# A change to a kernel

A Trainium2 kernel in Tile for eight cores. Each change is traced through the code before it is run; then its result is given, and at the end why.

## The inputs

From the reference program:

~~~python
D_MODEL = 1024
BATCH = 1
SEQ = 256
DEPTH = 1
NORM_EPS = 1e-5
ATT_HEAD_DIM = 128
ATT_HEADS_PER_GROUP = 4
DILATED_GROUPS = ((128, 1), (512, 4), (2048, 16))
N_ATT_GROUPS = len(DILATED_GROUPS)
N_ATT_HEADS = N_ATT_GROUPS * ATT_HEADS_PER_GROUP
ATT_OUT_WIDTH = ATT_HEADS_PER_GROUP * ATT_HEAD_DIM
REL_BUCKETS = 32
REL_MAX_DIST = 2048
RET_HEADS = 4
RET_DK = 128
RET_DV = 256
RET_CHUNK = 128
ROPE_BASE = 10000.0
PROJ_SPLITS = (
    N_ATT_HEADS * ATT_HEAD_DIM, N_ATT_HEADS * ATT_HEAD_DIM, N_ATT_HEADS * ATT_HEAD_DIM,
    RET_HEADS * RET_DK, RET_HEADS * RET_DK,
    RET_HEADS * RET_DV, RET_HEADS * RET_DV,
    D_MODEL, D_MODEL,
)
PROJ_WIDTH = sum(PROJ_SPLITS)
PROJ_OFFSETS = tuple(int(v) for v in np.cumsum(PROJ_SPLITS)[:-1])
N_EXPERTS = 32
TOP_K = 4
D_EXPERT = 1024
SWIGLU_LIMIT = 7.0
SWIGLU_ALPHA = 1.702
MOE_BLOCK = 256
kernel_name = "hybrid_dilated_retention_moe_block"
_drawn_inputs = setup_float32
def setup_float32(seed: int = 0) -> dict:
    key = jax.random.key(0)
    ks = jax.random.split(key, 16)
    D = D_MODEL
    nrm = jax.random.normal
    ret_w = RET_HEADS * RET_DV
    return {
        "x": nrm(ks[0], (BATCH, SEQ, D), jnp.float32),
        "norm_mix_g": 1.0 + 0.02 * nrm(ks[1], (DEPTH, D), jnp.float32),
        "w_in": nrm(ks[2], (DEPTH, D, PROJ_WIDTH), jnp.float32) * D ** -0.5,
        "rel_bias": 0.5 * nrm(ks[3], (REL_BUCKETS, N_ATT_HEADS), jnp.float32),
        "w_att_branch": nrm(ks[4], (DEPTH, ATT_OUT_WIDTH, D), jnp.float32) * ATT_OUT_WIDTH ** -0.5,
        "w_ret_branch": nrm(ks[5], (DEPTH, ret_w, D), jnp.float32) * ret_w ** -0.5,
        "w_out": nrm(ks[6], (DEPTH, D, D), jnp.float32) * D ** -0.5,
        "norm_ffn_g": 1.0 + 0.02 * nrm(ks[7], (DEPTH, D), jnp.float32),
        "w_router": nrm(ks[8], (DEPTH, D, N_EXPERTS), jnp.float32) * D ** -0.5,
        "b_router": 0.01 * nrm(ks[9], (DEPTH, N_EXPERTS), jnp.float32),
        "w1": nrm(ks[10], (DEPTH, N_EXPERTS, D, 2 * D_EXPERT), jnp.float32) * D ** -0.5,
        "b1": 0.01 * nrm(ks[11], (DEPTH, N_EXPERTS, 2 * D_EXPERT), jnp.float32),
        "w2": nrm(ks[12], (DEPTH, N_EXPERTS, D_EXPERT, D), jnp.float32) * D_EXPERT ** -0.5,
        "b2": 0.01 * nrm(ks[13], (DEPTH, N_EXPERTS, D), jnp.float32),
        "norm_final_g": 1.0 + 0.02 * nrm(ks[14], (D,), jnp.float32),
    }
def setup_float32(seed=0):
    import zlib
    import numpy as np
    out = dict(_drawn_inputs(seed))
    spreads = {}
    factors = {'b1': 8.0, 'b2': 8.0, 'norm_final_g': 2.874}
    for name, (base, spread) in spreads.items():
        noise = np.random.default_rng([zlib.crc32(name.encode()), seed]).standard_normal(out[name].shape)
        drawn = base * np.exp(spread * noise) if base else spread * noise
        out[name] = jnp.asarray(drawn.astype(out[name].dtype))
    for name, factor in factors.items():
        out[name] = (out[name] * factor).astype(out[name].dtype)
    return out
def setup_inputs():
    return {k: jnp.asarray(v).astype(jnp.bfloat16) for k, v in setup_float32(0).items()}
~~~

## The kernel

This version passes the check below. Parts that the changes do not touch are left out, as marked.

~~~python
import math
from contextlib import ExitStack
import ml_dtypes
import numpy as np
import concourse.bass as bass
import concourse.tile as tile
from concourse import mybir
from concourse.libnrt import PhysicalAddress
from concourse.replica_groups import get_dma_mask_from_physical, logical_to_physical_core_id
F32 = mybir.dt.float32
BF = mybir.dt.bfloat16
ALU = mybir.AluOpType
ACTF = mybir.ActivationFunctionType
AX = mybir.AxisListType
GROUPS = [list(range(8))]
CORES = ("core_a", "core_b", "hbm")
CAP = 64
NA, NB = 5, 4
DEPTH = 4
EPS = 1e-5
def input_shard_spec():
    return {
        "w1": (None, CORES, None, None),
        "b1": (None, CORES, None),
        "w2": (None, CORES, None, None),
        "b2": (None, CORES, None),
    }
def _t5_bucket(d):
    d_f = np.maximum(d, 1).astype(np.float32)
    large = 16 + (np.log(d_f / np.float32(16)) / np.float32(math.log(2048 / 16)) * np.float32(16)).astype(np.int32)
    large = np.minimum(large, 31)
    return np.where(d < 16, d, large)
def _constants():
    n = np.arange(384)
    dist = 255 - n
# ... lines 36 to 47 left out
def kernel(tc, ins, outs):
# ... lines 49 to 54 left out
    u_dram = nc.dram_tensor("u_scratch", [3, 384], BF)
# ... lines 56 to 58 left out
    V, S, G, T = nc.vector, nc.scalar, nc.gpsimd, nc.tensor
    NOSYNC = mybir.DependencyInfo(mybir.DependencyClass.NoSync, mybir.DependencyReason.DATA)
    SYNC = mybir.DependencyInfo(mybir.DependencyClass.Sync, mybir.DependencyReason.SCHED_ONLY)
    with ExitStack() as outer:
        keep = outer.enter_context(tc.tile_pool(name="keep", bufs=1))
        ring_a = outer.enter_context(tc.tile_pool(name="ring_a", bufs=NA))
        left = ExitStack()
        right = ExitStack()
        p0 = outer.enter_context(tc.tile_pool(name="p0", bufs=1))
        p1 = left.enter_context(tc.tile_pool(name="p1", bufs=1))
        pj = right.enter_context(tc.tile_pool(name="pj", bufs=1, side="right"))
        work = right.enter_context(tc.tile_pool(name="work", bufs=1, side="right"))
        xt = p1.tile([128, 2, 1024], BF, name="xt")
        xv = x_d[0].rearrange("(t p) d -> p t d", p=128)
        nc.sync.dma_start(out=xt[:], in_=xv)
        pid = nc.partition_id()
        odd = pid % 2
        j = pid // 2
        wdmas = []
        def chain(d):
            if len(wdmas) >= DEPTH:
                tc.add_manual_dep(d.ins, wdmas[-DEPTH].ins.name, SYNC, reason="stream depth")
            wdmas.append(d)
        def wdma(out_ap, in_ap, **kw):
            chain(nc.sync.dma_start(out=out_ap, in_=in_ap, **kw))
        grow = pj.tile([1, 1024], BF, name="grow")
        S.dma_start(out=grow[:], in_=ins["norm_mix_g"][0:1, :])
        onehot = pj.tile([35, 384], BF, name="onehot")
        S.dma_start(out=onehot[:], in_=c_onehot[:, :])
        rel3 = pj.tile([35, 3], BF, name="rel3")
        rv4 = ins["rel_bias"].rearrange("b (g h) -> b g h", g=3)
        G.dma_start(out=rel3[0:32, :].unsqueeze(2), in_=rv4[:, :, bass.ds(j, 1)])
        lgt = pj.tile([128, 1], F32, name="lgt")
        G.dma_start(out=lgt[:], in_=c_lg[:, bass.ds(j, 1)].partition_broadcast(128))
        vec = pj.tile([72, 128], BF, name="vec")
        G.dma_start(out=vec[64:72, :], in_=ins["norm_ffn_g"][0].rearrange("(k p) -> k p", p=128))
        G.dma_start(out=vec[0:64, :], in_=ins["b1"][0].rearrange("e (m p) -> (e m) p", p=128))
        wr = p1.tile([128, 32], BF, name="wr")
        G.dma_start(out=wr[:], in_=ins["w_router"][0][bass.ds(pid * 128, 128), :])
        wrk = pj.tile([128, 8, 32], BF, name="wrk")
        G.dma_start(out=wrk[:], in_=ins["w_router"][0].rearrange("(p k) n -> p k n", k=8))
        gk = pj.tile([128, 8], BF, name="gk")
        G.dma_start(out=gk[:], in_=ins["norm_ffn_g"][0].rearrange("(p k) -> p k", k=8))
        rope = pj.tile([128, 2, 2, 64], F32, name="rope")
        G.dma_start(out=rope[:], in_=c_rope[:, :, :].rearrange("(t p) s f -> p t s f", p=128), cond=(odd == 1))
        win = pj.tile([128, 8, 1152], BF, name="win")
        wv = w_in.rearrange("(k p) n -> p k n", p=128)
        par = j % 2
        pair_off = par * 1024 + (j // 2) * 256
        for b, ro in enumerate((0, 5632, 6656)):
            dst = win[:, :, b * 256 : (b + 1) * 256]
            if b == 0:
                nc.sync.dma_start(out=dst, in_=wv[:, :, bass.ds(pair_off, 256)], cond=(odd == 0))
            else:
                off = b * 1536 + pair_off + odd * (ro - b * 1536) + odd * j * 256 - odd * pair_off
                wdma(dst, wv[:, :, bass.ds(off, 256)])
        for b in range(3):
            nc.sync.dma_start(
                out=win[:, :, 768 + b * 128 : 768 + (b + 1) * 128],
                in_=wv[:, :, bass.ds(b * 1536 + 512 + j * 128, 128)],
                cond=(odd == 0),
            )
        for i in range(2):
            nc.sync.dma_start(
                out=win[:, :, i * 128 : (i + 1) * 128],
                in_=wv[:, :, bass.ds(4608 + 512 * i + j * 128, 128)],
                cond=(odd == 1),
            )
        wg = pj.tile([128, 8, 256], BF, name="wg")
        for i in range(2):
            wdma(
                wg[:, :, i * 128 : (i + 1) * 128], wv[:, :, bass.ds(7680 + 1024 * i + pid * 128, 128)]
            )
        wba = pj.tile([128, 1024], BF, name="wba")
        wbr = pj.tile([128, 2, 1024], BF, name="wbr")
        nc.sync.dma_start(out=wba[:], in_=ins["w_att_branch"][0][bass.ds(j * 128, 128), :], cond=(odd == 0))
        nc.sync.dma_start(
            out=wbr[:],
            in_=ins["w_ret_branch"][0][bass.ds(j * 256, 256), :].rearrange("(a p) n -> p a n", p=128),
            cond=(odd == 1),
        )
        wout = p1.tile([128, 8, 128], BF, name="wout")
        wor = pj.tile([128, 1024], BF, name="wor")
        wdma(wor[:], ins["w_out"][0][bass.ds(pid * 128, 128), :])
        wdma(wout[:], ins["w_out"][0].rearrange("(k p) n -> p k n", p=128)[:, :, bass.ds(pid * 128, 128)])
        xo = p1.tile([128, 2, 128], BF, name="xo")
        br = p1.tile([128, 32], BF, name="br")
        b2t = keep.tile([4, 1024], BF, name="b2t")
        gfin = keep.tile([128, 128], BF, name="gfin")
        wtiles = []
        rings = [ring_a]
        def load_w(n):
            e, r = divmod(n, 3)
            t = rings[-1].tile([128, 8192], BF, name="wt", tag="wt")
            if r < 2:
                v = t[:].rearrange("p (k h n) -> p k h n", k=8, h=2)
                src = w1[e].rearrange("(k p) (h n) -> p k h n", p=128, h=2)
                for kk in range(4):
                    k2 = slice(2 * kk, 2 * kk + 2)
                    for h in range(2):
                        wdma(v[:, k2, h, :], src[:, k2, h, r * 512 : (r + 1) * 512])
            else:
                v = t[:].rearrange("p (k n) -> p k n", k=8)
                src = w2[e].rearrange("(k p) n -> p k n", p=128)
                if e < 3:
                    for kk in range(8):
                        wdma(v[:, kk, :], src[:, kk, :])
                else:
                    for q in range(4):
                        f = slice(q * 256, (q + 1) * 256)
# ... lines 169 to 171 left out
        ident = keep.tile([128, 128], BF, name="ident")
        anti = pj.tile([128, 128], BF, name="anti")
        ltri = p1.tile([128, 128], BF, name="ltri")
        identf = keep.tile([128, 128], F32, name="identf")
        ones = keep.tile([128, 128], BF, name="ones")
# ... lines 177 to 179 left out
        mhalf = keep.tile([128, 2], F32, name="mhalf")
        V.memset(mhalf[:], -0.5)
        lnscale = pj.tile([128, 1], F32, name="lnscale")
        V.memset(lnscale[:], float(-0.5 * math.log(128.0)))
        warm = pj.tile([128, 1], F32, name="warm")
        S.activation(warm[:], lnscale[:], ACTF.Exp)
        vpid = nc.vector.partition_id()
        def rsqrt_eps(dst, mean):
            V.tensor_scalar(dst, mean, EPS, None, ALU.add)
            return G.tensor_tensor(dst, dst, mhalf[:], ALU.pow)
        outer_cc = ExitStack()
        gT = keep.tile([4, 2, 128], BF, name="gT")
        PgT = keep.tile([128, 2, 256], BF, name="PgT")
        xg = keep.tile([128, 8, 4 * CAP], BF, name="xg")
        vecT = keep.tile([128, 72], F32, name="vecT")
        pos = keep.tile([128, 2, 4], F32, name="pos")
        go = keep.tile([128, 2, 4], F32, name="go")
        gob = keep.tile([128, 2, 4], BF, name="gob")
        P = keep.tile([128, 2, 4, CAP], BF, name="P")
        count = keep.tile([128, 1], mybir.dt.int32, name="count")
        x2o = keep.tile([128, 2, 128], F32, name="x2o")
        iota64 = p1.tile([128, CAP], F32, name="iota64")
        with tc.psum_pool(name="ps", bufs=1) as ps:
            ssq = pj.tile([128, 2], F32, name="ssq")
            h = pj.tile([128, 2, 1024], BF, name="h")
            pay1 = p0.tile([128, 8, 256], F32, name="pay1")
            got1 = p0.tile([128, 8, 256], F32, name="got1")
            xgm = pay1[:].rearrange("p (t a) f -> p t (a f)", t=2)
            hl = pj.tile([128, 2, 1024], BF, name="hl")
            junk = hl[:, 0, :]
            gBs = []
            for hh in range(2):
                gb = ps.tile([128, 512], F32, name="gB", tag="a", bufs=3)
# ... lines 213 to 222 left out
            rs1 = pj.tile([128, 2], F32, name="rs1")
# ... lines 224 to 226 left out
            tpv = ps.tile([128, 72], BF, name="tpv", tag="tp", bufs=2)
            T.transpose(tpv[:], vec[:], ident[:72, :72])
            V.tensor_copy(vecT[:], tpv[:])
            hT = pj.tile([128, 8, 256], BF, name="hT")
            for k in range(8):
                tp = ps.tile([128, 2, 128], BF, name="tp", tag="tp", bufs=2)
# ... lines 233 to 235 left out
                if k % 2 == 0:
                    S.copy(hT[:, k, :], tpf)
                else:
                    V.tensor_copy(hT[:, k, :], tpf)
            G.affine_select(anti[:], ones[:], [[1, 128]], ALU.is_equal, 0.0, base=-127, channel_multiplier=1)
            V.tensor_copy(rel3[32:35, :], ident[32:35, 32:35])
            vpar = (vpid // 2) % 2
            relp = pj.tile([35, 3], BF, name="relp")
            V.tensor_copy(relp[:, 0:1], rel3[:, bass.ds(vpar * 2, 1)])
            V.tensor_copy(relp[:, 1:2], rel3[:, 1:2])
            V.tensor_copy(relp[:, 2:3], rel3[:, bass.ds(2 - vpar * 2, 1)])
            ups = ps.tile([3, 384], F32, name="ups", tag="a", bufs=3)
            T.matmul(ups[:], relp[:], onehot[:], start=True, stop=True)
            ub = pj.tile([3, 384], BF, name="ub")
            V.tensor_copy(ub[:], ups[:])
            G.dma_start(out=u_dram[:, :], in_=ub[:])
            tz = pj.tile([128, 3, 256], BF, name="tz")
            G.dma_start(out=tz[:], in_=bass.AP(u_dram, 0, [[1, 128], [384, 3], [1, 256]]), cond=(odd == 0))
            ij = got1[:, 0:2, :]
            G.iota(ij, [[-128, 2], [1, 256]], base=0, channel_multiplier=-1, allow_small_or_imprecise_dtypes=True)
            dec = pj.tile([128, 2, 256], F32, name="dec")
            S.activation(dec[:], ij, ACTF.Exp, bias=lnscale[:], scale=lgt[:])
            G.affine_select(dec[:], dec[:], [[-128, 2], [1, 256]], ALU.is_ge, 0.0, base=0, channel_multiplier=-1)
            G.affine_select(ltri[:], ones[:], [[1, 128]], ALU.is_gt, 0.0, base=0, channel_multiplier=-1)
            G.iota(iota64[:], [[1, CAP]], base=0, channel_multiplier=0, allow_small_or_imprecise_dtypes=True)
            V.tensor_copy(xo[:], xt[:, :, bass.ds(vpid * 128, 128)])
            G.dma_start(out=br[:], in_=ins["b_router"][0:1, :].partition_broadcast(128))
            G.dma_start(out=b2t[:], in_=ins["b2"][0])
            G.dma_start(
                out=gfin[:],
                in_=ins["norm_final_g"]
                .rearrange("(a d) -> a d", a=1)[:, bass.ds(pid * 128, 128)]
                .partition_broadcast(128),
            )
            for n in range(NA):
                load_w(n)
            weff = p1.tile([128, 32], F32, name="weff")
            xoT = p1.tile([128, 256], F32, name="xoT")
            wrf = p1.tile([128, 32], F32, name="wrf")
            sgate = pj.tile([128, 2, 256], F32, name="sgate")
            def side_work(q):
                gwr = q.tile([128, 8, 32], F32, name="gwr")
                V.tensor_tensor(gwr[:], wrk[:], gk[:].unsqueeze(2).to_broadcast([128, 8, 32]), ALU.mult)
                ghl = q.tile([128, 8, 2, 32], BF, name="ghl")
                V.tensor_copy(ghl[:, :, 0, :], gwr[:])
                V.tensor_tensor(ghl[:, :, 1, :], gwr[:], ghl[:, :, 0, :], ALU.subtract)
                worT = q.tile([128, 8, 128], BF, name="worT")
                for k2 in range(4):
                    tp = ps.tile([128, 2, 128], BF, name="tpw", tag="tp", bufs=2)
                    for i in range(2):
                        T.transpose(tp[:, i, :], wor[:].rearrange("p (n k) -> p k n", k=8)[:, 2 * k2 + i, :], ident[:])
                    S.copy(worT[:, 2 * k2 : 2 * k2 + 2, :], tp[:])
                pwe = ps.tile([128, 64], F32, name="pwe", tag="a", bufs=3)
                for k in range(8):
                    T.matmul(
                        pwe[:], worT[:, k, :], ghl[:, k, :, :].rearrange("p a n -> p (a n)"), start=k == 0, stop=k == 7
                    )
                V.tensor_copy(weff[:], pwe[:, 0:32])
                V.tensor_tensor(weff[:], weff[:], pwe[:, 32:64], ALU.add)
                tp = ps.tile([128, 2, 128], BF, name="tpx", tag="tp", bufs=2)
                for t in range(2):
                    T.transpose(tp[:, t, :], xo[:, t, :], ident[:])
                V.tensor_copy(xoT[:], tp[:].rearrange("p t q -> p (t q)"))
                gfo = q.tile([128, 1], F32, name="gfo")
                V.tensor_copy(gfo[:], vecT[:, bass.ds(vpid + 64, 1)])
                V.tensor_scalar(wrf[:], wr[:], gfo[:], None, ALU.mult)
                for i in range(2):
                    pp = ps.tile([128, 256], F32, name="pg", tag="a", bufs=3)
                    for k in range(8):
                        T.matmul(pp[:], wg[:, k, i * 128 : (i + 1) * 128], hT[:, k, :], start=k == 0, stop=k == 7)
                    S.activation(sgate[:, i, :], pp[:], ACTF.Tanh, scale=0.5)
                V.tensor_scalar(sgate[:], sgate[:], 0.5, 0.5, ALU.mult, ALU.add)
            got2 = p0.tile([128, 8, 256], BF, name="got2")
            pay3 = p0.tile([128, 194], F32, name="pay3")
            got3 = p0.tile([128, 8, 194], F32, name="got3")
            qgot = p0.tile([128, 768], BF, name="qgot")
            qown = pj.tile([128, 1536], BF, name="qown")
            cc = outer_cc.enter_context(
                tc.collective(replica_groups=GROUPS, shared_outs=[got1[:], got2[:], got3[:], qgot[:]], sems=4)
            )
            with tc.If(odd == 0) as role0:
                for a in range(2):
                    for half in range(2):
                        slot = (1 - vpar) if half else vpar
                        pp = ps.tile([128, 256], F32, name="pp", tag="a", bufs=3)
                        for k in range(8):
                            c0 = a * 256 + half * 128
                            T.matmul(pp[:], win[:, k, c0 : c0 + 128], hT[:, k, :], start=k == 0, stop=k == 7)
                        V.tensor_scalar(
                            qown[:, bass.ds(slot * 768 + a * 256, 256)], pp[:], 1.0 if a else 128**-0.5, None, ALU.mult
                        )
                for t in range(2):
                    pp = ps.tile([128, 256], F32, name="pp", tag="a", bufs=3)
                    for k in range(8):
                        T.matmul(
                            pp[:], hT[:, k, t * 128 : (t + 1) * 128], win[:, k, 512:768], start=k == 0, stop=k == 7
                        )
                    for half in range(2):
                        slot = (1 - vpar) if half else vpar
                        V.tensor_copy(
                            qown[:, bass.ds(slot * 768 + 512 + t * 128, 128)], pp[:, half * 128 : (half + 1) * 128]
                        )
            with role0.Else():
                V.memset(qown[:, 768:1536], 0.0)
            for arm in tc.SwitchCoreId([mybir.EngineType.Pool]):
                r = arm.logical % 8
                phys = logical_to_physical_core_id(arm.logical - r + (r ^ 2))
                target = PhysicalAddress.from_phys(phys)
                cc.remote_dma(
                    qgot[:],
                    qown[:, 768:1536],
                    remote_sem=cc.sems[3],
                    pid=target.pnc,
                    routing_id=target.rid,
                    dma_engine_mask=get_dma_mask_from_physical(arm.pa.phys, phys),
                )
            cc.wait_inc(cc.sems[3], 16, acquire=[qgot[:]])
            def retention(q):
                hlT = win[:, :, 768:1024]
                for t in range(2):
                    V.scalar_tensor_tensor(
                        hl[:, t, :], xgm[:, t, :], rs1[:, t : t + 1], h[:, t, :], ALU.mult, ALU.subtract
                    )
                rqk = ps.tile([128, 2, 256], F32, name="rqk", tag="b")
                for t in range(2):
                    for k in range(8):
                        T.matmul(
                            rqk[:, t, :],
                            hT[:, k, t * 128 : (t + 1) * 128],
                            win[:, k, 0:256],
                            start=t == 0 and k == 0,
# ... lines 367 to 369 left out
                for k in range(8):
                    tp = ps.tile([128, 2, 128], BF, name="tpl", tag="tp", bufs=2)
                    for t in range(2):
                        T.transpose(tp[:, t, :], hl[:, t, k * 128 : (k + 1) * 128], ident[:])
                    if k % 2 == 0:
                        S.copy(hlT[:, k, :], tp[:].rearrange("p t q -> p (t q)"))
                    else:
                        V.tensor_copy(hlT[:, k, :], tp[:].rearrange("p t q -> p (t q)"))
                for t in range(2):
# ... lines 379 to 388 left out
                qkr = q.tile([128, 2, 2, 64, 2], F32, name="qkr")
                cosb, sinb = rope[:, :, 0, :], rope[:, :, 1, :]
                for s in range(2):
                    t1, t2 = r5[:, :, s, :, 0], r5[:, :, s, :, 1]
                    for o, (c1, c2, op) in enumerate(((cosb, sinb, ALU.subtract), (sinb, cosb, ALU.add))):
                        ta = q.tile([128, 2, 64], F32, name="ta", bufs=2)
                        tb = q.tile([128, 2, 64], F32, name="tb", bufs=2)
# ... lines 396 to 398 left out
                vr = q.tile([128, 2, 256], F32, name="vr")
                gr = q.tile([128, 2, 256], F32, name="gr")
                sg = q.tile([128, 2, 256], F32, name="sg")
                qkT = q.tile([128, 2, 256], F32, name="qkT")
                for t in range(2):
                    pp = ps.tile([128, 512], F32, name="pvg", tag="a", bufs=3)
                    for i, src in enumerate((hT, hlT)):
                        for k in range(8):
                            T.matmul(
                                pp[:],
                                src[:, k, t * 128 : (t + 1) * 128],
                                win[:, k, 256:768],
                                start=i == 0 and k == 0,
                                stop=i == 1 and k == 7,
                            )
                    V.tensor_copy(vr[:, t, :], pp[:, 0:256])
                    S.activation(gr[:, t, :], pp[:, 256:512], ACTF.Copy, scale=0.5)
                    S.activation(sg[:, t, :], pp[:, 256:512], ACTF.Tanh, scale=0.5)
                    if t == 0:
                        for s in range(2):
                            tp = ps.tile([128, 2, 128], F32, name="tpr", tag="tp", bufs=2)
# ... lines 420 to 423 left out
                            V.tensor_copy(qkT[:, s, :], tp[:].rearrange("p t q -> p (t q)"))
                V.scalar_tensor_tensor(sg[:], sg[:], 1.0, gr[:], ALU.add, ALU.mult)
                sT = q.tile([128, 2, 256], F32, name="sT")
                for t in range(2):
                    pp = ps.tile([128, 256], F32, name="prs", tag="a", bufs=3)
# ... lines 429 to 436 left out
                pret = ps.tile([128, 2, 256], F32, name="pret", tag="b")
# ... lines 438 to 440 left out
                side_work(q)
                mv = q.tile([128, 2, 2], F32, name="mv")
                for t in range(2):
                    st = q.tile([128, 6], F32, name="st", bufs=2)
                    V.bn_stats(st[:], pret[:, t, :])
                    V.bn_aggr(mv[:, t, :], st[:])
                rv = q.tile([128, 2], F32, name="rv")
                rsqrt_eps(rv[:], mv[:, :, 1])
                rns = []
                for t in range(2):
                    rn = q.tile([128, 256], F32, name="rn", bufs=2)
# ... lines 452 to 455 left out
                retT = q.tile([128, 2, 2, 256], BF, name="retT")
                for t in range(2):
                    rn = rns[t]
                    if t == 0:
                        V.tensor_scalar(rn[:], rn[:], rv[:, 0:1], None, ALU.mult)
                    else:
                        S.activation(rn[:], rn[:], ACTF.Copy, scale=rv[:, 1:2])
                    tp = ps.tile([128, 2, 128], F32, name="tpo", tag="tp", bufs=2)
                    for s in range(2):
# ... lines 465 to 467 left out
                    V.tensor_tensor(retT[:, 1, :, t * 128 : (t + 1) * 128], tp[:], hi, ALU.subtract)
                return [(wbr[:, s, :], retT[:, u, s, :]) for u in range(2) for s in range(2)]
            def attention(q):
                qk = q.tile([128, 2, 256], BF, name="qk")
                for a in range(2):
                    pp = ps.tile([128, 256], F32, name="pp", tag="a", bufs=3)
                    for k in range(8):
                        c0 = 768 + a * 128
                        T.matmul(pp[:], win[:, k, c0 : c0 + 128], hT[:, k, :], start=k == 0, stop=k == 7)
                    S.activation(qk[:, a, :], pp[:], ACTF.Copy, scale=1.0 if a else 128**-0.5)
                vm = q.tile([128, 256], BF, name="vm")
                qs = [qown[:, 0:256], qk[:, 0, :], qgot[:, 0:256]]
                ks = [qown[:, 256:512], qk[:, 1, :], qgot[:, 256:512]]
                va = [qown[:, 512:768], vm[:], qgot[:, 512:768]]
                def values(t):
                    pp = ps.tile([128, 128], F32, name="pv", tag="a", bufs=3)
                    for k in range(8):
                        T.matmul(
                            pp[:], hT[:, k, t * 128 : (t + 1) * 128], win[:, k, 1024:1152], start=k == 0, stop=k == 7
                        )
                    S.copy(vm[:, t * 128 : (t + 1) * 128], pp[:])
                comb = q.tile([128, 256], BF, name="comb")
                for t in (1, 0):
                    nk = 128 * (t + 1)
                    sc = ps.tile([128, 3, 256], F32, name="sc", tag="sc")
# ... lines 493 to 511 left out
                    mx = q.tile([128, 1], F32, name="mx", bufs=2)
                    V.tensor_reduce(mx[:], sc[:, :, :nk], AX.XY, ALU.max, negate=True)
                    pe = q.tile([128, 3, 256], F32, name="pe", bufs=2)
                    den = q.tile([128, 1], F32, name="den", bufs=2)
                    S.activation(pe[:, :, :nk], sc[:, :, :nk], ACTF.Exp, bias=mx[:], accum_out=den[:])
                    V.reciprocal(den[:], den[:])
                    pn = q.tile([128, 3, 256], BF, name="pn", bufs=2)
                    V.tensor_scalar(pn[:, :, :nk], pe[:, :, :nk], den[:], None, ALU.mult)
                    pTs = []
                    for s in range(t + 1):
                        tp = ps.tile([128, 3, 128], BF, name="tpp", tag="tp", bufs=2)
                        for g in range(3):
                            T.transpose(tp[:, g, :], pn[:, g, s * 128 : (s + 1) * 128], ident[:])
                        pT = q.tile([128, 3, 128], BF, name="pT", bufs=3)
                        if s == 0:
                            V.tensor_copy(pT[:], tp[:])
                        else:
                            S.copy(pT[:], tp[:])
                        pTs.append(pT)
                    if t == 1:
                        values(0)
                    po = ps.tile([128, 128], F32, name="po", tag="b")
# ... lines 534 to 542 left out
                    V.tensor_copy(comb[:, t * 128 : (t + 1) * 128], po[:])
                return [(wba[:], comb[:])]
            def branch(operands):
                for m in range(8):
                    pp = ps.tile([128, 256], F32, name="pbr", tag="a", bufs=3)
                    for i, (w, v) in enumerate(operands):
                        T.matmul(
                            pp[:], w[:, m * 128 : (m + 1) * 128], v, start=i == 0, stop=i == len(operands) - 1
                        )
                    if m % 2 == 0:
                        V.tensor_copy(pay1[:, m, :], pp[:])
                    else:
                        S.copy(pay1[:, m, :], pp[:])
            with tc.If(odd == 0) as role:
                with tc.tile_pool(name="patt", bufs=1, side="right") as q:
                    branch(attention(q))
                    side_work(q)
            with role.Else():
                with tc.tile_pool(name="pret", bufs=1, side="right") as q:
                    branch(retention(q))
            def exchange(i, dst, src, **pattern):
                inc = cc.remote_dma_broadcast_einops(dst[:], src, remote_sem=cc.sems[i], **pattern)
                cc.wait_inc(cc.sems[i], inc, acquire=[dst[:]])
            exchange(
                0, got1, pay1[:].rearrange("p s f -> p (s f)"),
                rearrange="R p (S f) -> S p R f", sizes={"S": 8},
            )
            pg = right.enter_context(tc.tile_pool(name="pg", bufs=1, side="right", reuse_waits="tile"))
            got1v = got1[:].rearrange("p (r a) f -> p a f r", a=2)
            prs = pg.tile([128, 256], F32, name="prs")
            V.tensor_reduce(prs[:], got1v[:, 1, :, :], AX.X, ALU.add)
            m1 = pg.tile([128, 256], F32, name="m1")
            m1b = pg.tile([128, 256], F32, name="m1b")
            G.tensor_tensor(m1[:], got1[:, 0, :], got1[:, 2, :], ALU.add)
            G.tensor_tensor(m1b[:], got1[:, 4, :], got1[:, 6, :], ALU.add)
            mT = p1.tile([128, 256], F32, name="mT")
            V.tensor_tensor(mT[:], prs[:], sgate[:, 1, :], ALU.mult)
            V.tensor_tensor(m1[:], m1[:], m1b[:], ALU.add)
            V.tensor_tensor(m1[:], m1[:], sgate[:, 0, :], ALU.mult)
            pay2 = p0.tile([128, 256], BF, name="pay2")
            V.tensor_tensor(pay2[:], mT[:], m1[:], ALU.add)
            exchange(1, got2, pay2[:], repeat="R p f -> S p R f")
            V.tensor_tensor(mT[:], mT[:], m1[:], ALU.add)
            right.close()
            p3 = left.enter_context(tc.tile_pool(name="p3", bufs=1))
            work = left.enter_context(tc.tile_pool(name="work3", bufs=1))
            hf = got2[:].rearrange("p (t a) f -> p t (a f)", t=2)
            mo = p3.tile([128, 2, 4], F32, name="mo")
            rings.append(outer.enter_context(tc.tile_pool(name="ring_b", bufs=NB, side="right", reuse_waits="tile")))
            for n in range(NA, NA + NB):
                load_w(n)
            p3f = pay3[:, 128:194]
            got3b = got3[:, :, 0:128].bitcast(BF)
            pl = ps.tile([128, 2, 32], F32, name="pl", tag="a", bufs=3)
            for t in range(2):
                T.matmul(pl[:, t, :], mT[:, t * 128 : (t + 1) * 128], weff[:], start=True, stop=False)
                T.matmul(pl[:, t, :], xoT[:, t * 128 : (t + 1) * 128], wrf[:], start=False, stop=True)
            V.tensor_copy(p3f[:, 0:64], pl[:].rearrange("p t n -> p (t n)"))
            pd = ps.tile([128, 2, 128], F32, name="pd", tag="a", bufs=3)
            for t in range(2):
                for k in range(8):
                    T.matmul(
                        pd[:, t, :], got2[:, k, t * 128 : (t + 1) * 128], wout[:, k, :], start=k == 0, stop=k == 7
                    )
            V.tensor_tensor(x2o[:], pd[:], xo[:], ALU.add)
            for t in range(2):
                junk2 = work.tile([128, 128], F32, name="junk2", bufs=2)
                S.activation(junk2[:], x2o[:, t, :], ACTF.Square, scale=1 / 32, accum_out=p3f[:, 64 + t : 65 + t])
            V.tensor_copy(pay3[:, 0:128].bitcast(BF), x2o[:].rearrange("p t n -> p (t n)"))
            exchange(2, got3, pay3[:], repeat="R p f -> S p R f")
            outer_cc.close()
            logit = work.tile([128, 2, 32], F32, name="logit")
            mask = p3.tile([128, 2, 32], F32, name="mask")
            gate = p3.tile([128, 2, 32], F32, name="gate")
            negs = work.tile([128, 2], F32, name="negs")
# ... lines 618 to 621 left out
            sums = work.tile([128, 2], F32, name="sums")
            V.tensor_reduce(sums[:], got3[:, :, 192:194].rearrange("p r n -> p n r"), AX.X, ALU.add)
            rs2 = p3.tile([128, 2], F32, name="rs2")
# ... lines 625 to 632 left out
            lsum = work.tile([128, 64], F32, name="lsum")
# ... lines 634 to 639 left out
            for t in range(2):
                m8 = work.tile([128, 8], F32, name="m8", bufs=2)
# ... lines 642 to 644 left out
            for t in range(2):
                rp = work.tile([128, 32], F32, name="rp", bufs=2)
# ... lines 647 to 650 left out
            mob = p3.tile([128, 2, 4], BF, name="mob")
# ... lines 652 to 655 left out
            ppos = ps.tile([128, 2, 4], F32, name="ppos", tag="b")
# ... lines 657 to 659 left out
            maskb = work.tile([128, 2, 32], BF, name="maskb")
            V.tensor_copy(maskb[:], mask[:])
            ptot = ps.tile([128, 32], F32, name="ptot", tag="tp", bufs=2)
# ... lines 663 to 665 left out
            V.tensor_scalar(pos[:], pos[:], -1.0, None, ALU.add)
            def build_p():
                for t in range(2):
                    V.tensor_tensor(
                        P[:, t, :, :],
                        iota64[:].unsqueeze(1).to_broadcast([128, 4, CAP]),
                        pos[:, t, :].unsqueeze(2).to_broadcast([128, 4, CAP]),
                        ALU.is_equal,
                    )
            def gather_k(ps, k):
                pp = ps.tile([128, 256], F32, name="pxg", tag="a", bufs=3)
# ... lines 677 to 689 left out
            def gates(t):
                ex = work.tile([128, 32], F32, name="ex", bufs=2)
                S.activation(ex[:], logit[:, t, :], ACTF.Exp, bias=negs[:, t : t + 1])
                gs = work.tile([128, 1], F32, name="gs", bufs=2)
                V.scalar_tensor_tensor(
                    gate[:, t, :], ex[:], 1.0, mask[:, t, :], ALU.mult, ALU.mult, accum_out=gs[:]
                )
                V.reciprocal(gs[:], gs[:])
                V.tensor_scalar(gate[:, t, :], gate[:, t, :], gs[:], None, ALU.mult)
# ... lines 699 to 707 left out
        tail = outer.enter_context(tc.tile_pool(name="tail", bufs=1, reuse_waits="tile"))
        work = outer.enter_context(tc.tile_pool(name="work2", bufs=2, reuse_waits="tile"))
        partf = pay1[:].rearrange("p s f -> p (s f)")[:, 0:1024]
        goh = tail.tile([128, 2, 4], F32, name="goh")
# ... lines 712 to 716 left out
        with tc.psum_pool(name="ps2", bufs=1, reuse_waits="tile") as ps:
            banks = [[ps.tile([128, 2, 256], F32, name=f"acc{t}{h}") for h in range(2)] for t in range(2)]
            acc = [[banks[t][q % 2][:, q // 2, :] for q in range(4)] for t in range(2)]
            def build_pgt():
                Pg = tail.tile([128, 2, 4, CAP], BF, name="Pg")
# ... lines 722 to 729 left out
                for p in range(2):
                    tp = ps.tile([128, 2, 128], BF, name="tpg", tag="gu", bufs=2)
# ... lines 732 to 736 left out
                tpg = ps.tile([4, 2, 128], BF, name="tpgT", tag="gu", bufs=2)
                for t in range(2):
                    T.transpose(tpg[:, t, :], gob[:, t, :], ident[:])
                V.tensor_copy(gT[:], tpg[:])
            def add_b2():
                for t in range(2):
                    for q in range(4):
                        T.matmul(
                            acc[t][q],
                            gT[:, t, :],
                            b2t[:, q * 256 : (q + 1) * 256],
                            start=False,
                            stop=False,
                            skip_group_check=True,
                        )
            state = {"n": NA + NB, "ring": 0}
            def load_next():
                if state["n"] < 12:
                    rings.append(rings[0] if state["ring"] < NA else rings[1])
                    state["ring"] = (state["ring"] + 1) % (NA + NB)
                    load_w(state["n"])
                    state["n"] += 1
            def overflow(q):
# ... lines 760 to 763 left out
                for k in range(8):
                    tp = ps.tile([128, 2, 128], BF, name="tpf", tag="gu", bufs=2)
# ... lines 766 to 773 left out
                gov = q.tile([128, 2, 4], F32, name="gov")
# ... lines 775 to 778 left out
                for e in range(4):
                    gvb = g2[:, 1536:2048].bitcast(F32).rearrange("p (t n) -> p t n", t=2)
                    V.tensor_copy(gvb, gov[:, :, e : e + 1].to_broadcast([128, 2, 128]))
                    pgb = ps.tile([128, 256], F32, name="pgb", tag="py")
# ... lines 783 to 786 left out
                    for m in range(8):
# ... lines 788 to 791 left out
                        gu = ps.tile([128, 2, 256], F32, name="guf", tag="gu", bufs=2)
# ... lines 793 to 795 left out
                        gc = work.tile([128, 4, CAP], F32, name="gc")[:].rearrange("p a s -> p (a s)")
                        V.tensor_scalar(gc, gu[:, 0, :], b1v[:, e, 0, m : m + 1], 7.0, ALU.add, ALU.min)
                        uc = work.tile([128, 4, CAP], F32, name="uc")[:].rearrange("p a s -> p (a s)")
                        V.tensor_scalar(uc, gu[:, 1, :], b1v[:, e, 1, m : m + 1], 7.0, ALU.add, ALU.min)
                        V.tensor_scalar(uc, uc, -7.0, 1.0, ALU.max, ALU.add)
                        th = work.tile([128, 4, CAP], F32, name="th")[:].rearrange("p a s -> p (a s)")
# ... lines 802 to 804 left out
                        af = q.tile([128, 256], BF, name="af")
# ... lines 806 to 827 left out
                )
                cc2.wait_inc(cc2.sems[2], inc, acquire=[redo])
                pf = ps.tile([128, 256], F32, name="pf", tag="gu", bufs=2)
                for r in range(8):
# ... lines 832 to 834 left out
                inc = cc2.remote_dma_broadcast_einops(got5, pay5, remote_sem=cc2.sems[3], repeat="R p f -> S p R f")
                cc2.wait_inc(cc2.sems[3], inc, acquire=[got5])
                V.tensor_copy(got4, got5)
            def w1_half(ps, wt, e, r, act):
                gu = ps.tile([128, 2, 4, CAP], F32, name="gu", bufs=2)
# ... lines 840 to 849 left out
                gub = work.tile([128, 2, 4, CAP], F32, name="gub")
# ... lines 851 to 858 left out
                gc = work.tile([128, 4, CAP], F32, name="gc")
                V.tensor_scalar(gc[:], gub[:, 0], 7.0, None, ALU.min)
                th = work.tile([128, 4, CAP], F32, name="th")
                S.activation(th[:], gc[:], ACTF.Tanh, scale=0.851)
                uc = work.tile([128, 4, CAP], F32, name="uc")
                V.tensor_scalar(uc[:], gub[:, 1], 7.0, -7.0, ALU.min, ALU.max)
                V.scalar_tensor_tensor(uc[:], uc[:], 1.0, gc[:], ALU.add, ALU.mult)
                V.scalar_tensor_tensor(act[:, r * 4 : r * 4 + 4, :], th[:], 1.0, uc[:], ALU.add, ALU.mult)
            def w2_part(e, act, py, chunks):
                for m in chunks:
                    for k in range(8):
                        T.matmul(
                            py[:, m, :],
                            wtiles[3 * e + 2][:, k, m * 128 : (m + 1) * 128],
                            act[:, k, :],
                            start=k == 0,
                            stop=k == 7,
                        )
            def to_rows(yT, ytp, yb, chunks):
                for m in chunks:
                    T.transpose(ytp[:, m, :], yT[:, m, :, :].rearrange("p a s -> p (a s)"), ident[:])
                half = slice(chunks[0], chunks[-1] + 1)
                (S.copy if chunks[0] % 4 == 0 else V.tensor_copy)(yb[:, half, :], ytp[:, half, :])
            def combine(p, yb, q):
                for t in range(2):
                    T.matmul(
                        acc[t][q],
                        PgT[:, p, t * 128 : (t + 1) * 128],
                        yb.rearrange("p m d -> p (m d)"),
                        start=p == 0 and q < 2,
                        stop=p == 1,
                        skip_group_check=True,
                    )
            for e in range(4):
                act = work.tile([128, 8, CAP], BF, name="act")
# ... lines 894 to 899 left out
                if e < 3:
                    py = ps.tile([128, 8, CAP], F32, name="py")
                if e % 2 == 0:
                    yT = work.tile([128, 8, 2, CAP], BF, name="yT")
# ... lines 904 to 908 left out
                if e == 1:
                    yb = work.tile([128, 8, 128], BF, name="yb", bufs=1)
                    ytp = ps.tile([128, 8, 128], BF, name="ytp")
# ... lines 912 to 916 left out
                if e == 1:
                    rx = ring_a.tile([128, 8192], BF, name="wt", tag="wt")
# ... lines 919 to 924 left out
                if e == 3:
                    def finish(q, yq):
                        ytp = ps.tile([128, 2, 128], BF, name="ytpq", tag="py" if q % 2 else "ytp")
                        yb = work.tile([128, 2, 128], BF, name="ybq")
                        for m in range(2):
                            lhs = yT[:, 2 * q + m, 0, :], yq[:, m, :]
                            for a in range(2):
                                T.transpose(ytp[64 * a : 64 * a + 64, m, :], lhs[a], ident[:])
                        (S.copy if q % 2 == 0 else V.tensor_copy)(yb[:], ytp[:])
                        combine(1, yb[:], q)
                        f = slice(q * 256, (q + 1) * 256)
                        V.tensor_copy(part[:, 0, f], acc[0][q])
                        S.copy(part[:, 1, f], acc[1][q])
                    yqs = []
                    for q in range(4):
                        py = ps.tile([128, 2, CAP], F32, name="pyq", tag="gu", bufs=2)
# ... lines 941 to 949 left out
                        yq = work.tile([128, 2, CAP], BF, name="yq")
# ... lines 951 to 961 left out
            )
            cc2.wait_inc(cc2.sems[0], inc, acquire=[redf])
            yfin = work.tile([128, 2, 128], F32, name="yfin", bufs=1)
            for t in range(2):
                pf = ps.tile([128, 128], F32, name="pf", tag="ytp" if t == 0 else "py")
# ... lines 967 to 969 left out
            def finish_rows(dst):
                junk3 = work.tile([128, 2, 128], F32, name="junk3", bufs=1)
                rows = dst[:, 0:128].bitcast(BF).rearrange("p (t d) -> p t d", t=2)
                for t in range(2):
                    S.activation(
                        junk3[:, t, :], yfin[:, t, :], ACTF.Square, scale=1 / 32, accum_out=dst[:, 128 + t : 129 + t]
                    )
                    V.tensor_tensor(rows[:, t, :], yfin[:, t, :], gfin[:], ALU.mult)
            finish_rows(pay4)
            inc = cc2.remote_dma_broadcast_einops(got4, pay4, remote_sem=cc2.sems[1], repeat="R p f -> S p R f")
            cc2.wait_inc(cc2.sems[1], inc, acquire=[got4])
            tc.no_sync_barrier()
            with tc.If(most > CAP):
                with tc.tile_pool(name="over", bufs=1) as q:
                    overflow(q)
            sq = work.tile([128, 2], F32, name="sq")
            V.tensor_reduce(sq[:], got4[:, :, 128:130].rearrange("p r n -> p n r"), AX.X, ALU.add)
            rf = work.tile([128, 2], F32, name="rf")
# ... lines 988 to 997 left out
~~~

## The check

Each version is built for the chip and then run in the instruction-level simulator with its race detector on. The run must end, and the outputs must be finite and agree with the reference within bounds. A version can fail by a data race, a semaphore race, a deadlock, NaN or inf, wrong values, a read of memory that it has not written, or a refusal by the build. The simulator fills memory that was never written with NaN and refuses most reads of bytes that still belong to an earlier tile. Tile gives a tile its slot at its first write; tiles of one tag take their slots in the order in which the code first writes them, while other ready work may be reordered; a deadlock over slots is found when the kernel is built. The race detector takes semaphore waits and drains, with what follows from them, as order. Queue order serves between TensorE's matmuls and transposes, except in the row-tile case below; on another engine it does not order a compute instruction's write after an earlier compute instruction's read, whatever the distance. It also counts as data races, when nothing orders them, two engines on one PSUM bank and 32-partition quadrant, reads included; two matmuls from different row tiles of one tiling mode into one bank and quadrant; and two Pool instructions in which different Q7 cores both read or both write the same 16 partitions, the cores being counted from each operand's start partition. A wait on an engine's compute instruction covers its earlier compute instructions. Most reads of SBUF or PSUM bytes last written under another tensor's name are refused, padding included.

## Change 1, to the kernel above

~~~diff
--- before.py
+++ after.py
@@ -125,10 +125,7 @@
                 cond=(odd == 1),
             )
         wg = pj.tile([128, 8, 256], BF, name="wg")
-        for i in range(2):
-            wdma(
-                wg[:, :, i * 128 : (i + 1) * 128], wv[:, :, bass.ds(7680 + 1024 * i + pid * 128, 128)]
-            )
+        wdma(wg[:], wv[:, :, bass.ds(7680 + odd * 1024 + j * 256, 256)])
         wba = pj.tile([128, 1024], BF, name="wba")
         wbr = pj.tile([128, 2, 1024], BF, name="wbr")
         nc.sync.dma_start(out=wba[:], in_=ins["w_att_branch"][0][bass.ds(j * 128, 128), :], cond=(odd == 0))
@@ -272,8 +269,9 @@
             weff = p1.tile([128, 32], F32, name="weff")
             xoT = p1.tile([128, 256], F32, name="xoT")
             wrf = p1.tile([128, 32], F32, name="wrf")
-            sgate = pj.tile([128, 2, 256], F32, name="sgate")
-            def side_work(q):
+            sgate = [pj.tile([128, 256], F32, name=f"sgate{i}") for i in range(2)]
+            gsend = hl[:, 0, :].bitcast(F32)[:, 0:256]
+            def side_work(q, kind):
                 gwr = q.tile([128, 8, 32], F32, name="gwr")
                 V.tensor_tensor(gwr[:], wrk[:], gk[:].unsqueeze(2).to_broadcast([128, 8, 32]), ALU.mult)
                 ghl = q.tile([128, 8, 2, 32], BF, name="ghl")
@@ -299,19 +297,22 @@
                 gfo = q.tile([128, 1], F32, name="gfo")
                 V.tensor_copy(gfo[:], vecT[:, bass.ds(vpid + 64, 1)])
                 V.tensor_scalar(wrf[:], wr[:], gfo[:], None, ALU.mult)
-                for i in range(2):
+                for half in range(2):
                     pp = ps.tile([128, 256], F32, name="pg", tag="a", bufs=3)
                     for k in range(8):
-                        T.matmul(pp[:], wg[:, k, i * 128 : (i + 1) * 128], hT[:, k, :], start=k == 0, stop=k == 7)
-                    S.activation(sgate[:, i, :], pp[:], ACTF.Tanh, scale=0.5)
-                V.tensor_scalar(sgate[:], sgate[:], 0.5, 0.5, ALU.mult, ALU.add)
+                        T.matmul(
+                            pp[:], wg[:, k, half * 128 : (half + 1) * 128], hT[:, k, :], start=k == 0, stop=k == 7
+                        )
+                    dst = sgate[kind][:] if half == kind else gsend
+                    S.activation(dst, pp[:], ACTF.Tanh, scale=0.5)
+                    V.tensor_scalar(dst, dst, 0.5, 0.5, ALU.mult, ALU.add)
             got2 = p0.tile([128, 8, 256], BF, name="got2")
             pay3 = p0.tile([128, 194], F32, name="pay3")
             got3 = p0.tile([128, 8, 194], F32, name="got3")
             qgot = p0.tile([128, 768], BF, name="qgot")
             qown = pj.tile([128, 1536], BF, name="qown")
             cc = outer_cc.enter_context(
-                tc.collective(replica_groups=GROUPS, shared_outs=[got1[:], got2[:], got3[:], qgot[:]], sems=4)
+                tc.collective(replica_groups=GROUPS, shared_outs=[got1[:], got2[:], got3[:], qgot[:], sgate[0][:], sgate[1][:]], sems=5)
             )
             with tc.If(odd == 0) as role0:
                 for a in range(2):
@@ -336,19 +337,25 @@
                             qown[:, bass.ds(slot * 768 + 512 + t * 128, 128)], pp[:, half * 128 : (half + 1) * 128]
                         )
             with role0.Else():
-                V.memset(qown[:, 768:1536], 0.0)
-            for arm in tc.SwitchCoreId([mybir.EngineType.Pool]):
-                r = arm.logical % 8
-                phys = logical_to_physical_core_id(arm.logical - r + (r ^ 2))
-                target = PhysicalAddress.from_phys(phys)
-                cc.remote_dma(
-                    qgot[:],
-                    qown[:, 768:1536],
-                    remote_sem=cc.sems[3],
-                    pid=target.pnc,
-                    routing_id=target.rid,
-                    dma_engine_mask=get_dma_mask_from_physical(arm.pa.phys, phys),
-                )
+                V.memset(qown[:, 768:776], 0.0)
+            def to_core(flip, sem, pick):
+                for arm in tc.SwitchCoreId([mybir.EngineType.Pool]):
+                    r = arm.logical % 8
+                    phys = logical_to_physical_core_id(arm.logical - r + (r ^ flip))
+                    target = PhysicalAddress.from_phys(phys)
+                    dst, src = pick(r)
+                    cc.remote_dma(
+                        dst,
+                        src,
+                        remote_sem=sem,
+                        pid=target.pnc,
+                        routing_id=target.rid,
+                        dma_engine_mask=get_dma_mask_from_physical(arm.pa.phys, phys),
+                    )
+            def pair_half(r):
+                n = 8 if r % 2 else 768
+                return qgot[:, 0:n], qown[:, 768 : 768 + n]
+            to_core(2, cc.sems[3], pair_half)
             cc.wait_inc(cc.sems[3], 16, acquire=[qgot[:]])
             def retention(q):
                 hlT = win[:, :, 768:1024]
@@ -438,7 +445,7 @@
                 T.matmul(pret[:, 0, :], sT[:, 0, 0:128], vr[:, 0, :], start=True, stop=True)
                 T.matmul(pret[:, 1, :], sT[:, 0, 128:256], vr[:, 0, :], start=True, stop=False)
                 T.matmul(pret[:, 1, :], sT[:, 1, 128:256], vr[:, 1, :], start=False, stop=True)
-                side_work(q)
+                side_work(q, 1)
                 mv = q.tile([128, 2, 2], F32, name="mv")
                 for t in range(2):
                     st = q.tile([128, 6], F32, name="st", bufs=2)
@@ -556,17 +563,21 @@
             with tc.If(odd == 0) as role:
                 with tc.tile_pool(name="patt", bufs=1, side="right") as q:
                     branch(attention(q))
-                    side_work(q)
+                    side_work(q, 0)
             with role.Else():
                 with tc.tile_pool(name="pret", bufs=1, side="right") as q:
                     branch(retention(q))
-            def exchange(i, dst, src, **pattern):
+            def exchange(i, dst, src, after=None, **pattern):
                 inc = cc.remote_dma_broadcast_einops(dst[:], src, remote_sem=cc.sems[i], **pattern)
+                if after is not None:
+                    after()
                 cc.wait_inc(cc.sems[i], inc, acquire=[dst[:]])
             exchange(
                 0, got1, pay1[:].rearrange("p s f -> p (s f)"),
+                after=lambda: to_core(1, cc.sems[4], lambda r: (sgate[r % 2][:], gsend)),
                 rearrange="R p (S f) -> S p R f", sizes={"S": 8},
             )
+            cc.wait_inc(cc.sems[4], 16, acquire=[sgate[0][:], sgate[1][:]])
             pg = right.enter_context(tc.tile_pool(name="pg", bufs=1, side="right", reuse_waits="tile"))
             got1v = got1[:].rearrange("p (r a) f -> p a f r", a=2)
             prs = pg.tile([128, 256], F32, name="prs")
@@ -576,9 +587,9 @@
             G.tensor_tensor(m1[:], got1[:, 0, :], got1[:, 2, :], ALU.add)
             G.tensor_tensor(m1b[:], got1[:, 4, :], got1[:, 6, :], ALU.add)
             mT = p1.tile([128, 256], F32, name="mT")
-            V.tensor_tensor(mT[:], prs[:], sgate[:, 1, :], ALU.mult)
+            V.tensor_tensor(mT[:], prs[:], sgate[1][:], ALU.mult)
             V.tensor_tensor(m1[:], m1[:], m1b[:], ALU.add)
-            V.tensor_tensor(m1[:], m1[:], sgate[:, 0, :], ALU.mult)
+            V.tensor_tensor(m1[:], m1[:], sgate[0][:], ALU.mult)
             pay2 = p0.tile([128, 256], BF, name="pay2")
             V.tensor_tensor(pay2[:], mT[:], m1[:], ALU.add)
             exchange(1, got2, pay2[:], repeat="R p f -> S p R f")
~~~

### Trace

1. Hunks in order.
 - `wg`: two loads of 128 columns become one load of 256, at `7680 + odd * 1024 + j * 256`.
 - `sgate`: one `[128, 2, 256]` tile becomes two `[128, 256]` F32 tiles in `pj`; `gsend` is a float32 view of `hl[:, 0, :]`; `side_work` gains `kind`.
 - The gate loop: `half` replaces `i`; the output goes to `sgate[kind]` or `gsend`; the affine runs per half.
 - `tc.collective`: both `sgate` tiles join `shared_outs`, and `sems` goes from 4 to 5.
 - Odd cores memset `qown[:, 768:776]` only; `to_core` wraps the Pool switch; `pair_half` sends 8 or 768 columns.
 - Calls become `side_work(q, 1)` and `side_work(q, 0)`.
 - `exchange` gains `after`; exchange 0 sends `gsend` on `sems[4]`, and a wait for 16 follows.
 - The two multiplies read `sgate[1][:]` and `sgate[0][:]`.

2. The weight columns. `PROJ_SPLITS` sums to 3*1536 + 2*512 + 2*1024 = 7680 before the two last sections, so `odd` picks the section and `j * 256` the column pair. Core 0 (j=0) loads 7680..7935; core 1 loads 8704..8959; core 5 (j=2, odd) loads 9216..9471; core 7 (j=3) loads 9472..9727, which ends at PROJ_WIDTH = 9728. The destination is the full `[128, 8, 256]` of `wg`, which the loop reads as columns 0..127 and 128..255. The stream has one DMA fewer, and `chain` counts by list position, so its depth of 4 still points to an earlier DMA. In bounds and fully written.

3. Do the halves go to the right core? The old columns for core pid began at pid*128 in each section. In the new load, `half` 0 is j*256 = (2j)*128 and `half` 1 is (2j+1)*128. On an even core, kind 0: half 0 goes to `sgate[0]`, half 1 to `gsend`. On an odd core, kind 1: half 0 goes to `gsend`, half 1 to `sgate[1]`. The send picks `(sgate[r % 2][:], gsend)` with target `r ^ 1`. Core 0 sends section 0, columns 128..255, to core 1's `sgate[0]`; core 1 sends section 1, columns 0..127, to core 0's `sgate[1]`. Cores 6 and 7 do the same with columns 768..1023. Each core ends with both gates at its own pid*128. The multiplies keep index 1 with `prs`, the odd contributions, and 0 with `m1`, the even ones. The values match the old ones, and the transfer stays float32.

4. `gsend` as storage. `hl[:, 0, :]` is 1024 bf16 = 2048 bytes, 512 float32 after the bitcast, of which 0:256 covers bf16 columns 0..511. Does retention still need those bytes? It writes `hl`, and the eight `T.transpose(tp[:, t, :], hl[:, t, k * 128 : (k + 1) * 128], ident[:])` steps copy it into `hlT`; the later printed matmuls read `hlT`. `side_work(q, 1)` comes after `pret`, so the Tanh into `gsend` is a write after those reads in the same tensor, which Tile orders by its access history. Lines 379 to 388 are left out and cannot be judged. On even cores `hl[:, 0, :]` had only been scratch through `junk`, and all 256 float32 columns get written by the Tanh. The tensor name stays `hl`, so the DMA does not read bytes under another name. The start is at a bf16 column 0, aligned for float32.

5. Operands of the loop. `S.activation(dst, pp[:], ACTF.Tanh, scale=0.5)` goes from PSUM to SBUF float32; `V.tensor_scalar(dst, dst, 0.5, 0.5, ...)` has equal input and output ranges. With VectorE's two-port mode, the Trainium skill (VectorE: DVE Perf Modes) warns of partial overlap; here source and destination coincide, so each element is read and written at its own place. `pp` stays on tag `a` with 3 buffers, and each is read by one activation before its release, so no slot cycle is added.

6. `qown` and `qgot`. Odd cores write `qown[:, 768:776]`, and `pair_half` with r % 2 = 1 sends `qown[:, 768:776]`: written equals read. Even cores fill slots 0 and 1, 768 columns each, so their 768-column read is also written. `r ^ 2` keeps parity, so core 1 sends 8 columns to core 3 and core 0 sends 768 to core 2; source and destination shapes agree within each arm. On odd cores `qgot[:, 8:768]` is now never written. Who reads it? `qs`, `ks` and `va` in `attention`, which only the even arm calls. No other printed line reads it; `overflow` is partly left out and not guessed at.

7. Does a small send still raise 16? The Trainium skill (DMA: Bandwidth & Descriptors) says the full 16 stands for all data landed whatever the number of engines used. The transfer has 128 partitions in either size. The send keeps its target and its `dma_engine_mask`, and `cc.wait_inc(cc.sems[3], 16, ...)` meets the same count. `sems[4]` receives one send per core, from `r ^ 1` alone, and is waited once for 16. No other line increments it, so no second send can fill the count.

8. Can the new send or wait hang? Exchange 0 issues its broadcast, then `after()` issues `to_core(1, cc.sems[4], ...)`, then comes the wait on `sems[0]`, then that on `sems[4]`. Every core puts both sends ahead of both waits in this part. The send needs `gsend`, written in the role arm, which waits for nothing of the partner's gate. No cycle appears.

9. Receive-side races. Core 0's `sgate[1]` is written only by core 1's DMA, and core 1's `sgate[0]` only by core 0's. The partner never targets the tile that a core writes locally. The tiles are in the shared set when the collective opens, before either send. `cc.wait_inc(cc.sems[4], 16, acquire=[sgate[0][:], sgate[1][:]])` precedes both multiplies, so the remote bytes have landed and Tile has a producer for the reads. The locally written tile keeps its V write as an earlier access.

10. Reuse after `right.close()`. `ring_b` may take `pj` bytes on the right side. `sgate` is released after the acquire and the V multiplies, so no remote write can land in a later weight tile. `gsend` is released after its send as an accessor, and `ring_b` has `reuse_waits="tile"`. A completion of the send, not its issue, must be the release; the send is a traced DMA with `gsend` as source, and Tile makes the semaphores for DMA reads. The collective closes after `pj` does, while it lists `sgate`. Does its close touch those tiles? The printed lines show only `outer_cc.close()`, and the Trainium skill does not say; this remains the open point and gives no fault by itself.

11. Space. Two tiles of 1024 bytes per partition replace one of 2048; `gsend` costs nothing, and `wg` keeps its size. The growth is nil or alignment only.

12. Weighing. The values, counts, written ranges and orders all come out, and no certain fault has been found. The riskiest new access is the partner's DMA into `sgate`, in a pool that closes before the collective; the acquire on `sems[4]` before both multiplies, with the releases after them, closes the data side. Remaining doubt lies in the builder's handling of a shared tile whose pool closes first and in unseen lines. The forecast is a pass.

Verdict before the run: it passes the check (chance of passing: 77 in 100).

### Result

The version passed the check.

## Why change 1 passed

A near version failed with a data race:

~~~text
concourse.bass_interp.WorkerRaceCondition: Worker process crashed during simulation: 1 (exit code 1), 5 (exit code 1)
Worker 1 raised bass_rust.RaceCondition: Multi-core race on sgate_320: prior op issued by core 0, current op issued by core 1 (detected on core 0)
WRITE(sgate_320) without proper synchronization with prior op WRITE(sgate_320) which is core 0 DVE instruction #54, but this WRITE is only synchronized with core 0 DVE instructions through #9.
[cut]
~~~

From that version to this one (the hunks that bear on the fault; one other is left out):

~~~diff
--- before.py
+++ after.py
@@ -270,7 +270,7 @@
             xoT = p1.tile([128, 256], F32, name="xoT")
             wrf = p1.tile([128, 32], F32, name="wrf")
-            sgate = pj.tile([128, 2, 256], F32, name="sgate")
+            sgate = [pj.tile([128, 256], F32, name=f"sgate{i}") for i in range(2)]
             gsend = hl[:, 0, :].bitcast(F32)[:, 0:256]
-            def side_work(q, i):
+            def side_work(q, kind):
                 gwr = q.tile([128, 8, 32], F32, name="gwr")
                 V.tensor_tensor(gwr[:], wrk[:], gk[:].unsqueeze(2).to_broadcast([128, 8, 32]), ALU.mult)
@@ -304,5 +304,5 @@
                             pp[:], wg[:, k, half * 128 : (half + 1) * 128], hT[:, k, :], start=k == 0, stop=k == 7
                         )
-                    dst = sgate[:, i, :] if half == i else gsend
+                    dst = sgate[kind][:] if half == kind else gsend
                     S.activation(dst, pp[:], ACTF.Tanh, scale=0.5)
                     V.tensor_scalar(dst, dst, 0.5, 0.5, ALU.mult, ALU.add)
@@ -313,5 +313,5 @@
             qown = pj.tile([128, 1536], BF, name="qown")
             cc = outer_cc.enter_context(
-                tc.collective(replica_groups=GROUPS, shared_outs=[got1[:], got2[:], got3[:], qgot[:], sgate[:]], sems=5)
+                tc.collective(replica_groups=GROUPS, shared_outs=[got1[:], got2[:], got3[:], qgot[:], sgate[0][:], sgate[1][:]], sems=5)
             )
             with tc.If(odd == 0) as role0:
@@ -575,8 +575,8 @@
             exchange(
                 0, got1, pay1[:].rearrange("p s f -> p (s f)"),
-                after=lambda: to_core(1, cc.sems[4], lambda r: (sgate[:, r % 2, :], gsend)),
+                after=lambda: to_core(1, cc.sems[4], lambda r: (sgate[r % 2][:], gsend)),
                 rearrange="R p (S f) -> S p R f", sizes={"S": 8},
             )
-            cc.wait_inc(cc.sems[4], 16, acquire=[sgate[:]])
+            cc.wait_inc(cc.sems[4], 16, acquire=[sgate[0][:], sgate[1][:]])
             pg = right.enter_context(tc.tile_pool(name="pg", bufs=1, side="right", reuse_waits="tile"))
             got1v = got1[:].rearrange("p (r a) f -> p a f r", a=2)
~~~

The easiest place to break is the partner's unsynchronised push into `sgate`. Nothing tells core 1 how far core 0 has got with its gate work, so the detector accepts the push only where it lands in columns that core 0 does not write.

On core 0, kind 0 writes `sgate[0]` and core 1 sends to `sgate[1]` through `(sgate[r % 2][:], gsend)`; core 1 writes `sgate[1]` and receives into `sgate[0]`. Local writer and remote writer therefore never share a tile. The reads are held by `acquire=[sgate[0][:], sgate[1][:]]`, which makes later readers wait for 16 on `sems[4]`.

The near version used one tile, and its parameter `i` was overwritten by the `for i in range(2)` of the `worT` transposes inside `side_work`: with `i` left at 1, core 0 wrote `sgate[:, 1, :]`, and core 1 pushed `sgate[:, 1, :]`. The message reports core 1's write to `sgate_320` against core 0's DVE instruction #54, with order known only through #9. #54 is likely the affine `V.tensor_scalar(dst, dst, 0.5, 0.5, ...)`.

Both writes go to the same columns on core 0, and the detector refused the pair. The rule, inferred from the message and from the fix, is that a remote write and an unordered local write must not overlap. That the near version's bytes are safe on a chip is not run.

The trace in hindsight. The forecast was right. Step 9 decided it: "The partner never targets the tile that a core writes locally". Step 4 miscounts with "the eight `T.transpose(...)` steps": 8 values of k times 2 of t make 16, of which 8 read `hl[:, 0, :]`. Step 10's doubt, a shared tile whose pool closes before the collective, is settled for the simulator, as is the part of step 4 that rested on left-out lines. The chip is not run.

To carry over. When a peer's DMA and a local engine fill different parts of one shared buffer with no order between them, check that the parts are really disjoint, with each index as it stands where it is used; a parameter overwritten by an inner loop's `i` made them overlap in the near version, which was refused as a multi-core race.
